# A change to a kernel

A Trainium2 kernel in raw Bass. Each change is traced through the code before it is run; then its result is given, and at the end why.

## The inputs

From the reference program:

~~~python
D_MODEL = 1024
BATCH = 1
SEQ = 128
DEPTH = 1
DEC_BATCH = 1
DEC_SEQ = 512
PAST_LEN = 128
GRID_W = 64
HR = 4
DK_R = 128
DV_R = 128
RET_CHUNK = 64
HG = 4
DK_G = 64
DV_G = 128
GATE_RANK = 16
GLA_TAU = 16.0
GLA_CHUNK = 16
MIX_W = HR * DV_R + HG * DV_G
IN_SIZES = (HR * DK_R, HR * DK_R, HR * DV_R, HR * DV_R,
            HG * DK_G, HG * DK_G, HG * DV_G, HG * DV_G,
            GATE_RANK, GATE_RANK)
IN_COLS = sum(IN_SIZES)
N_GROUPS = 4
EXPERTS_PER_GROUP = 8
N_EXPERTS = N_GROUPS * EXPERTS_PER_GROUP
TOP_K_INNER = 2
D_EXPERT = 256
ROPE_BASE = 10000.0
EPS = 1e-6
kernel_name = 'hybrid_retention_gla_hmoe_diffusion_step'
~~~

The reference program's inputs, by name, type and shape:

~~~text
x_prompt: float32 [1, 128, 1024]
x_sample: float32 [1, 512, 1024]
state_ret_fwd: float32 [1, 1, 4, 128, 128]
state_ret_bwd: float32 [1, 1, 4, 128, 128]
state_gla_fwd: float32 [1, 1, 4, 64, 128]
state_gla_bwd: float32 [1, 1, 4, 64, 128]
c: float32 [1, 1024]
c_ctx: float32 [1024]
w_ada: float32 [1, 1024, 6144]
b_ada: float32 [1, 6144]
norm1_w: float32 [1, 1024]
w_in: float32 [1, 1024, 3616]
ret_decay_fwd: float32 [1, 4]
ret_decay_bwd: float32 [1, 4]
ret_norm_w: float32 [1, 512]
gla_gate_w_fwd: float32 [1, 16, 256]
gla_gate_b_fwd: float32 [1, 256]
gla_gate_w_bwd: float32 [1, 16, 256]
gla_gate_b_bwd: float32 [1, 256]
gla_norm_w: float32 [1, 512]
w_out: float32 [1, 1024, 1024]
norm2_w: float32 [1, 1024]
router_group_w: float32 [1, 1024, 4]
router_group_b: float32 [1, 4]
router_expert_w: float32 [1, 1024, 32]
router_expert_b: float32 [1, 32]
expert_w_gate: float32 [1, 32, 1024, 256]
expert_w_up: float32 [1, 32, 1024, 256]
expert_w_down: float32 [1, 32, 256, 1024]
final_norm_w: float32 [1024]
~~~

## The kernel

This version passes the check below. Parts that the changes do not touch are left out, as marked.

~~~python
from contextlib import ExitStack
import concourse.bass as bass
from concourse import mybir
P = 128
D = 1024
KC = D // P
N_LAT = 512
N_CTX = 128
T = N_LAT + N_CTX
TILES = T // P
CTX = TILES - 1
LT = N_LAT // P
HEADS = 4
GLA_DK = 64
GRID_W = 64
RANK = 16
NE = 32
NG = 4
# ... lines 19 to 21 left out
SLOTS = 64
MAX_OVER = 19
BLOCKS = NE + MAX_OVER
EARLY = 3
NOWHERE = 65536
EPS = 1e-6
ITEM = 256
UNIT = KC * ITEM
RING = 4
# ... lines 31 to 64 left out
AX = mybir.AxisListType.X
class Steps:
    def __init__(self, sem, order):
        self.sem, self.order, self.n = sem, list(order), 0
    def done(self, ins, key):
        assert self.order[self.n] == key, (self.order[self.n], key)
        self.n += 1
        ins.then_inc(self.sem, 1)
    def wait(self, eng, key):
        eng.wait_ge(self.sem, self.order.index(key) + 1)
# ... lines 75 to 95 left out
def plan_banks():
    jobs = [("mr",)]
    jobs += [job for job in START if job[0] != "ada"]
    for i, (name, _, w) in enumerate(IN_ITEMS):
# ... lines 100 to 108 left out
        if name == "glr":
            jobs += [("z", d, g, part) for d in range(2) for g in range(2) for part in ("lat", "ctx")]
        n = i - LEVEL_AFTER
        if 0 <= n <= len(LEVELS):
            jobs += [("lev", n, m, a) for m in range(len(LEV_TILES)) for a in range(2)]
        if i == CARRY_AFTER + 1:
            jobs += [("kT", d, g) for d in range(2) for g in range(2)]
# ... lines 116 to 130 stand in the diff
             ("o", "g", 1), ("rs", 0, 2), ("rs", 0, 3), ("T", "g", 0),
             ("o", "g", 2), ("rst", 0), ("rst", 1), ("T", "g", 1),
             ("o", "g", 3), ("T", "g", 2), ("o", "r", "ctx")] + [("rs", 1, s) for s in range(LT)]
    order += [("T", "g", 3), ("o", "r", 0)]
    for h in range(1, HEADS):
        order += [("rs", h + 1, s) for s in range(LT) if h + 1 < HEADS] + [("T", "r", "ctx" if h == 1 else h - 2), ("o", "r", h)]
# ... lines 137 to 139 left out
def build(nc, inp, outs):
# ... lines 141 to 144 left out
    JOBS, LOADS = plan_banks(), plan_loads()
# ... lines 146 to 148 left out
    with ExitStack() as ctx:
# ... lines 150 to 162 left out
        X = xf.rearrange("p (t c) -> p t c", t=TILES)
        G = sb("attention", [P, 5 * 4 * T])
        ident = sb("ident", [P, P])
        onorm = [sb(f"onorm{n}", [P, 4, P]) for n in range(2)]
        idx = sb("slot_tokens", [SLOTS, BLOCKS], I32)
        idxc = [sb("slot_tokens_now", [SLOTS, 1], I32)]
        sidx = sb("slot_rows", [P, BLOCKS], I32)
        sidxc = [sb("slot_rows_now", [P, 1], I32)]
        ss_part = sb("context_squares", [P, 1])
# ... lines 172 to 176 left out
        S = sb("small", [P, 1000])
# ... lines 178 to 189 left out
        ring = [W[:, u * UNIT:(u + 1) * UNIT] for u in range(RING)]
# ... lines 191 to 204 left out
        hT = H[:, :].rearrange("p (k t) -> p k t", k=KC)
# ... lines 206 to 228 left out
        hnT = G[:, 0:D].rearrange("p (k t) -> p k t", k=KC)
        mt = [G[:, (1 + n) * D:(2 + n) * D] for n in range(2)]
        hn = [G[:, (3 + n) * D:(4 + n) * D] for n in range(2)]
        a2b = [G[:, (5 + n) * D:(6 + n) * D] for n in range(2)]
        g1b = [G[:, (7 + n) * D:(8 + n) * D] for n in range(2)]
        b2b = [G[:, (9 + n) * D:(10 + n) * D] for n in range(2)]
        rtw = G[:, 11 * D:11 * D + KC * 36].rearrange("p (k n) -> p k n", k=KC)
        rk0 = 11 * D + KC * 36
        kones, ktri = G[:, rk0:rk0 + P], G[:, rk0 + P:rk0 + 2 * P]
# ... lines 238 to 243 stand in the diff
        exb += [G[:, 5 * D:11 * D]]
        exd = [v[:, 2 * UNIT:3 * UNIT].rearrange("p (j n) -> p j n", j=FC) for v in exb]
        exgu = [v[:, 0:2 * UNIT].rearrange("p (a k f) -> p a k f", a=2, k=KC) for v in exb]
        xg = [G[0:SLOTS, n * D:(n + 1) * D] for n in range(TOKS)]
        xte = [G[:, 3 * D + n * 512:3 * D + (n + 1) * 512].rearrange("p (k s) -> p k s", k=KC) for n in range(2)]
        yb = [G[:, 4 * D + n * 512:4 * D + (n + 1) * 512] for n in range(2)]
# ... lines 250 to 257 left out
        modr = small(P)
# ... lines 259 to 264 left out
        ss, rstd = small(TILES), small(TILES)
        lg = small(2, HEADS)
# ... lines 267 to 305 left out
        def bk(job):
            return bank[where(job)[0]]
        def is_filled(eng, job):
            b, turn = where(job)
            eng.wait_ge(filled[b], turn + 1)
        def is_drained(eng, job):
            b, turn = where(job)
            eng.wait_ge(drained[b], turn + 1)
        def drains(ins, job):
            ins.then_inc(drained[where(job)[0]], 1)
        landed = [sem(f"ring{n}_landed") for n in range(RING)]
# ... lines 317 to 326 left out
        s_bc, s_rt, s_fin = sem("norm2_rows_landed"), sem("router_landed"), sem("final_rows_landed")
# ... lines 328 to 330 left out
        dve_order = []
# ... lines 332 to 361 left out
        for job, block in plan_outputs():
# ... lines 363 to 372 left out
            elif job == ("rs", "ctx"):
                dve_order += ["cmask"]
            elif job == ("rkT",):
                dve_order += ["kdec"]
            elif job[0] == "rs" and job[2] == LT - 1:
                dve_order += [("rm", job[1])]
            if job == ("T", "r", 2):
# ... lines 380 to 385 stand in the diff
        act_order += [("ss2", t) for t in range(CTX)] + ["ss2part", ("ss2", CTX), "rexp"]
        pool_order += [("rs2", t) for t in range(TILES)]
        dve = Steps(sem("vector_steps"), dve_order)
        act = Steps(sem("scalar_steps"), act_order)
# ... lines 390 to 421 left out
        def load_ready(eng, n):
            eng.wait_ge(landed[n % RING], 16 * (n // RING + 1))
# ... lines 424 to 443 left out
        def _(sp):
            for n in range(len(LOADS)):
# ... lines 446 to 448 left out
                sp.dma_start(dst, src).then_inc(landed[n % RING], 16)
# ... lines 450 to 457 left out
            def mod_rows(m, dst):
                for cond in range(2):
                    sp.dma_start(dst[cond], mod_dram[cond:cond + 1, m * D:(m + 1) * D].partition_broadcast(P)).then_inc(s_bc, 16)
            sp.wait_ge(s_sums, 32 * 4)
            for cond in range(2):
                sp.dma_start(modr[cond * 32:(cond + 1) * 32, :], mod_raw[cond:cond + 1, :].rearrange("a (c n) -> (a c) n", n=P)
                             ).then_inc(s_modr, 16)
            dve.wait(sp, "modr")
            for cond in range(2):
                sp.dma_start(mod_dram[cond:cond + 1, 2 * D:6 * D].rearrange("a (c n) -> (a c) n", n=P),
                               modr[cond * 32:(cond + 1) * 32, :]).then_inc(s_modw, 16)
            is_filled(sp, ("o", "g", HEADS - 1))
# ... lines 470 to 477 stand in the diff
            is_filled(sp, ("o", "r", HEADS - 2))
            mod_rows(4, a2b)
            is_drained(sp, ("T", "r", HEADS - 1))
            sp.wait_ge(s_out, 16 * 2)
# ... lines 482 to 484 left out
            for cond, dst in enumerate((g2l, g2d)):
                for half in range(2):
                    sp.dma_start(dst[half * SLOTS:(half + 1) * SLOTS, :],
                                 mod_dram[cond:cond + 1, 5 * D + half * 512:5 * D + (half + 1) * 512].partition_broadcast(SLOTS)
                                 ).then_inc(s_g2, 16)
            load_used(sp, len(LOADS) - 1)
            load_gate_up(3, 3, gu_landed[3])
# ... lines 492 to 501 stand in the diff
            load_down(6, 6, dn_landed[6])
            for e in range(WEIGHTS, NE):
                b = e % WEIGHTS
                sp.wait_ge(gu_filled, e - WEIGHTS + 1)
# ... lines 506 to 535 left out
        def _(pool):
            chain = [0]
            def link(ins):
                chain[0] += 1
                ins.then_inc(pool_chain, 1)
                pool.wait_ge(pool_chain, chain[0])
            pool_done(nc.gpsimd.memset(cS32, 0.0), "cS32")
            pool.dma_start(modr[0:2 * KC, :], b_ada[0, 0:2 * D].rearrange("(k p) -> k p", p=P)).then_inc(s_row, 16)
            pool.dma_start(modr[2 * KC:3 * KC, :], norm1_w[0].rearrange("(k p) -> k p", p=P)).then_inc(s_row, 16)
# ... lines 545 to 556 left out
            for d, v in enumerate((rdf, rdb)):
                pool.dma_start(lg[:, d, :], v[0:1, :].partition_broadcast(P)).then_inc(s_cols, 16)
# ... lines 559 to 585 left out
            for i, (name, _, w) in enumerate(IN_ITEMS):
                if name in ("rq", "rk"):
                    for c in range(2):
                        a, h = ("rq", "rk").index(name), 2 * ((i - 3) % 2) + c
                        n = 2 * (i - 3) + c
                        is_drained(pool, ("p", i, c, "lat"))
# ... lines 592 to 642 left out
            dve.wait(pool, "idx")
# ... lines 644 to 675 left out
        def _(sc):
            chain = [0]
            def link(ins):
                chain[0] += 1
                ins.then_inc(act_chain, 1)
                sc.wait_ge(act_chain, chain[0])
# ... lines 682 to 694 left out
            def turned_half(t):
                job = ("xT", t, 0)
                is_filled(sc, job)
                drains(f(hT[:, 0:4, t * P:(t + 1) * P], bk(job)[:, :].rearrange("p (k t) -> p k t", k=4), ACT.Copy), job)
# ... lines 699 to 707 left out
            for t in range(TILES):
                is_drained(sc, ("xT", t, 0))
                is_drained(sc, ("xT", t, 1))
# ... lines 711 to 734 left out
            for i, (name, _, w) in enumerate(IN_ITEMS):
                if i in SUMS_READ:
                    read_sums(SUMS_READ[i])
                if name in ("gv", "rv"):
                    off = (512 if name == "gv" else 0) + ITEM * ((i - 7) % 2)
                    for t in range(TILES):
                        is_filled(sc, ("v", i, t))
                        drains(f(vv[:, t, off:off + ITEM], bk(("v", i, t))[:, 0:ITEM], ACT.Copy), ("v", i, t))
                else:
                    for c in range(max(1, w // P)):
                        n = 2 * (i - 3) + c
                        for part, lo, hi in (("lat", 0, N_LAT), ("ctx", N_LAT, T)):
# ... lines 747 to 749 left out
                            if name == "gq":
                                drains(f(gqk[:, 0, c, lo:hi], src, ACT.Copy, scale=GLA_DK ** -0.5), job)
                            elif name == "gk":
                                drains(f(gqk[:, 1, c, lo:hi], src, ACT.Copy), job)
                            elif name == "glr":
                                drains(f(glrT[:, lo:hi], src[0:2 * RANK, :], ACT.Copy), job)
                            elif name in ("rq", "rk"):
                                a, h = ("rq", "rk").index(name), 2 * ((i - 3) % 2) + c
                                s = float(P) ** -0.5 if a else 1.0
                                if part == "lat":
# ... lines 760 to 765 left out
                                    drains(f(raw[n % 2], src, ACT.Copy, scale=s), job)
                                else:
                                    drains(f(rqk[:, a, h, lo:hi], src, ACT.Copy, scale=s), job)
                            else:
                                h = 2 * ((i - 11) % 2) + c + (4 if name == "gr" else 0)
                                if i == 11 and c == 0 and part == "lat":
                                    is_drained(sc, ("rot", 6, 1))
                                    dve.wait(sc, ("strip", HEADS - 1))
                                drains(f(gates[:, h, lo:hi], src, ACT.Silu), job)
# ... lines 775 to 800 left out
                if i == CARRY_AFTER + 1:
                    for d in range(2):
                        for g in range(2):
                            job = ("kT", d, g)
                            is_filled(sc, job)
                            drains(f(kTok[:, 4 * d:4 * d + 4, g, :], bk(job)[:, :].rearrange("p (n c) -> p n c", n=4),
# ... lines 807 to 813 left out
            for d, v in enumerate((new_gf, new_gb)):
                is_drained(sc, ("gu", d, 0))
                sc.dma_start(v[0, 0].rearrange("(g a) d e -> (a d) g e", a=2), gsout[:, d]).then_inc(s_gout, 16)
            for job, b in plan_outputs():
# ... lines 818 to 821 left out
                if job[0] == "o":
                    if b[0] == "r" and b[1] != "ctx" and b[1] < HEADS - 1:
                        query_tables(b[1] + 1)
                    if b == ("r", HEADS - 1):
                        dve.wait(sc, ("rm", HEADS - 1))
                        pool_s.wait(sc, ("qd", HEADS - 1))
                        for t in range(TILES):
                            sc.dma_start(X[:, t, :], xs[t * P:(t + 1) * P, :] if t < LT else x_prompt[0]).then_inc(s_x2[t], 16)
# ... lines 830 to 832 left out
                    else:
                        is_filled(sc, job)
                        if BLOCKS_OUT.index(b):
                            dve.wait(sc, ("ms", BLOCKS_OUT[BLOCKS_OUT.index(b) - 1]))
                        src = bk(job)[:, :].rearrange("p (a e) -> p a e", a=4)
                    act.done(f(sq, src, ACT.Square), ("sq", b))
                if job[0] == "rst":
                    d = job[1]
                    is_filled(sc, job)
# ... lines 842 to 867 stand in the diff
                f(xg[e], none[0:SLOTS, 0:1].to_broadcast([SLOTS, D]), ACT.Copy).then_inc(tokens_zero, 1)
            dve.wait(sc, "diffs")
            act.done(f(rdiff, rdiff, ACT.Exp), "rexp")
            def turned_tokens(e, n, free):
# ... lines 872 to 895 left out
            for t in range(TILES):
                sc.wait_ge(x3_ready, t + 1)
                f(yp[t][:, D:2 * D], xe[t], ACT.Square, accum_out=ss[:, t:t + 1]).then_inc(ss3_ready, 1)
        @block.vector
        def _(dv):
            chain = [0]
            def link(ins):
                chain[0] += 1
                ins.then_inc(dve_chain, 1)
                dv.wait_ge(dve_chain, chain[0])
            v = nc.vector
            def mean_square(out, total, n):
                return v.tensor_scalar(out, total, 1.0 / n, EPS, ALU.mult, ALU.add)
            dv.wait_ge(s_ident, 32)
            def turned_half(t):
                job = ("xT", t, 1)
                is_filled(dv, job)
                drains(v.tensor_copy(hT[:, 4:KC, t * P:(t + 1) * P], bk(job)[:, :].rearrange("p (k t) -> p k t", k=4)), job)
            def modulation(m):
# ... lines 915 to 918 left out
                drains(ins, job)
            for t in range(TILES):
                act.wait(dv, ("ss", t))
# ... lines 922 to 924 left out
                if t == 2:
                    is_filled(dv, ("mr",))
                    drains(v.tensor_copy(first_mod_rows[0], bk(("mr",))[:, :]), ("mr",))
                    is_filled(dv, ("bT",))
                    drains(v.tensor_copy(bn.rearrange("p m k -> p (m k)"), bk(("bT",))[:, 0:3 * KC]), ("bT",))
# ... lines 930 to 932 left out
            is_drained(dv, ("bT",))
# ... lines 934 to 940 left out
            is_drained(dv, ("mT", 1))
# ... lines 942 to 944 left out
            for t in range(TILES):
                is_drained(dv, ("xT", t, 0))
                is_drained(dv, ("xT", t, 1))
# ... lines 948 to 951 left out
            def level_scores(n):
                for m, (t0, t1) in enumerate(LEV_TILES):
                    for a in range(2):
# ... lines 955 to 959 left out
                        if n == 0:
                            drains(v.tensor_copy(dst, src), job)
                        else:
                            mask = masks[n - 1].bitcast(U32).unsqueeze(1).unsqueeze(1).to_broadcast([P, t1 - t0, 2, P])
                            if (m, a) == (0, 0):
                                is_drained(dv, ("lev", n - 1, 2, 1))
                            drains(v.copy_predicated(dst, mask, src), job)
# ... lines 967 to 985 left out
            for i, (name, _, w) in enumerate(IN_ITEMS):
                if name == "glr":
                    dv.wait_ge(s_cols, 16 * 6)
                    for d in range(2):
                        for g in range(2):
                            for part, lo, hi in (("lat", 0, N_LAT), ("ctx", N_LAT, T)):
# ... lines 992 to 994 left out
                                drains(ins, job)
                    is_drained(dv, ("z", 1, 1, "ctx"))
# ... lines 997 to 1008 left out
                if rots_after(i, 0) is not None or i in (3, 4, 5, 6):
                    for c in range(2):
# ... lines 1011 to 1018 left out
                        drains(v.tensor_tensor(rqk[:, a, h, 0:N_LAT], rqk[:, a, h, 0:N_LAT], rsin, ALU.add), job)
                        is_drained(dv, job)
# ... lines 1021 to 1043 left out
                if i == CARRY_AFTER + 1:
                    dv.wait_ge(s_gs0, 32)
                    for n in range(4):
                        for d in range(2):
# ... lines 1048 to 1050 left out
                            if n == 0:
                                drains(v.tensor_copy(gsout[:, d], src), job)
                                continue
                            t = (n - 1, LT - n)[d]
                            if n >= 2:
                                is_drained(dv, ("gu", d, n - 1))
                            link(v.scalar_tensor_tensor(gst[:, d, n, 0], gst[:, d, n - 1, 0], dec[:, 2 * d, t:t + 1], src[:, 0],
                                                        ALU.mult, ALU.add))
                            drains(v.scalar_tensor_tensor(gst[:, d, n, 1], gst[:, d, n - 1, 1], dec[:, 2 * d + 1, t:t + 1],
# ... lines 1060 to 1062 left out
            def centre(b):
# ... lines 1064 to 1071 left out
                drains(v.memset(marks[:, n:n + 1], 0.0), job)
            def squares(b):
                act.wait(dv, ("sq", b))
                if BLOCKS_OUT.index(b):
                    dve.wait(dv, ("on", BLOCKS_OUT[BLOCKS_OUT.index(b) - 1]))
                link(v.tensor_reduce(st2, sq, AX, ALU.add))
                dve.done(mean_square(st2, st2, P), ("ms", b))
            def scaled(b):
# ... lines 1080 to 1082 left out
                if b[0] == "g":
# ... lines 1084 to 1086 left out
                    drains(v.memset(marks[:, n:n + 1], 0.0), ("o", *b))
                else:
                    dve.done(v.tensor_tensor(o, o, roots, ALU.mult), ("on", b))
            def gate_block(b):
# ... lines 1091 to 1093 left out
                if b[1] == "ctx":
# ... lines 1095 to 1097 left out
                    drains(ins, job)
                else:
                    h = h0 + b[1]
                    drains(v.scalar_tensor_tensor(hT[:, h, 0:N_LAT], bk(job)[:, :], nw[:, h:h + 1], gates[:, h, 0:N_LAT],
                                                  ALU.mult, ALU.mult), job)
            for job, b in plan_outputs():
                if job[0] == "o":
                    n = BLOCKS_OUT.index(b)
                    if n:
                        scaled(BLOCKS_OUT[n - 1])
                    if b[0] == "r":
                        centre(b)
                    squares(b)
                elif job[0] == "T":
                    if job == ("T", "r", 2):
                        scaled(BLOCKS_OUT[-1])
                    gate_block(b)
                    if job == ("T", "g", 0):
                        dv.wait_ge(s_mrow, 16 * 4)
                        dv.wait_ge(s_modr, 16 * 2)
                        link(v.tensor_tensor(modr[0:64, :], modr[0:64, :], brow[0:64, :], ALU.add))
# ... lines 1119 to 1121 left out
                elif job == ("rs", "ctx"):
                    is_filled(dv, job)
                    drains(v.tensor_tensor(cmask, bk(job)[:, :].rearrange("p (h t) -> p h t", h=HEADS),
                                           strips[:, :, N_LAT - P:N_LAT], ALU.mult), job)
                    is_drained(dv, job)
                    dve.done(v.memset(st3[:, 0:1], 0.0), "cmask")
                elif job == ("rkT",):
# ... lines 1129 to 1133 left out
                    drains(v.memset(st3[:, 1:2], 0.0), job)
                    dve.done(v.memset(st3[:, 2:3], 0.0), "kdec")
                elif job[0] == "rs":
# ... lines 1137 to 1143 left out
                    drains(v.tensor_tensor(rmask[h][:, s], bk(job)[:, :], strips[:, h, x0:x0 + N_LAT], ALU.mult), job)
                    if s == LT - 1:
                        is_drained(dv, job)
                        dve.done(v.memset(st3[:, 3:4], 0.0), ("rm", h))
# ... lines 1148 to 1153 stand in the diff
                low = kiota[:, C_LOW - C_IOTA:C_LOW - C_IOTA + n].unsqueeze(1).to_broadcast([P, t1 - t0, n])
                up = kiota[:, 0:n].unsqueeze(1).to_broadcast([P, t1 - t0, n])
                m, eq, i = rows(m, t0, t1), rows(eq, t0, t1), rows(i, t0, t1)
                link(v.tensor_reduce(m, x, AX, ALU.max))
                link(v.tensor_tensor(eq, x, m.unsqueeze(2).to_broadcast([P, t1 - t0, n]), ALU.is_equal))
# ... lines 1159 to 1167 left out
            def choose(t0, t1, part):
                nt = t1 - t0
                shape = [P, nt, NG, EPG]
                def by_group(x):
                    return rows(x, t0, t1).unsqueeze(3).to_broadcast(shape)
                def by_expert(x):
                    return rows(x, t0, t1).unsqueeze(2).to_broadcast(shape)
                gl, el = lgt[:, t0:t1, 0:NG], lgt[:, t0:t1, NG:].rearrange("p t (g j) -> p t g j", g=NG)
                group_max(gl, g_max, g_hot, g_at, t0, t1, NG)
                link(v.tensor_tensor(rows(em, t0, t1), el, by_group(g_hot), ALU.mult))
                link(v.tensor_reduce(rows(es, t0, t1), rows(em, t0, t1).rearrange("p t g j -> p t j g"), AX, ALU.add))
                group_max(rows(es, t0, t1), m1, hot1, at1, t0, t1, EPG)
                link(v.scalar_tensor_tensor(rows(es2, t0, t1), rows(hot1, t0, t1), -3.0e38, rows(es, t0, t1), ALU.mult, ALU.add))
                group_max(rows(es2, t0, t1), m2, hot2, at2, t0, t1, EPG)
                link(v.tensor_tensor(rows(both, t0, t1), rows(hot1, t0, t1), rows(hot2, t0, t1), ALU.add))
                o = rows(oo, t0, t1).rearrange("p t (g j) -> p t g j", g=NG)
                dve.done(v.tensor_tensor(o, by_group(g_hot), by_expert(both), ALU.mult), ("OO", part))
                for k, h in enumerate((hot1, hot2)):
                    o = hot[:, k, t0:t1].rearrange("p t (g j) -> p t g j", g=NG)
                    link(v.tensor_tensor(o, by_group(g_hot), by_expert(h), ALU.mult))
                link(v.tensor_tensor(gat_hot[:, :, t0:t1], hot[:, :, t0:t1],
                                     gat[:, :, t0:t1].unsqueeze(3).to_broadcast([P, 2, nt, NE]), ALU.mult))
                link(v.tensor_tensor(rows(gd, t0, t1), gl, rows(g_max, t0, t1).unsqueeze(2).to_broadcast([P, nt, NG]), ALU.subtract))
                diff = v.tensor_tensor(rdiff[:, TILES * NG + t0:TILES * NG + t1], rows(m2, t0, t1), rows(m1, t0, t1), ALU.subtract)
                if t1 == TILES:
                    dve.done(diff, "diffs")
                else:
                    link(diff)
            products = picked.rearrange("p (k t e) -> p k t e", k=2, e=NE)
            pick_p = rsmall(2, TILES)
            def place_picks(t0, t1, part):
# ... lines 1199 to 1207 left out
                else:
                    drains(ins, job)
            for t in range(TILES):
                cond = int(t == CTX)
                for n in range(4):
                    job = ("mix", t, n)
                    cc = slice(n * ITEM, (n + 1) * ITEM)
                    is_filled(dv, job)
                    drains(v.tensor_tensor(mt[t % 2][:, cc], bk(job)[:, 0:ITEM], g1b[cond][:, cc], ALU.mult), job)
                    if t == CTX:
# ... lines 1218 to 1226 stand in the diff
                    dve.done(v.tensor_tensor(X[:, t, :], X[:, t, :], mt[t % 2], ALU.add), ("x2", t))
# ... lines 1228 to 1258 stand in the diff
            sca = kiota[:, C_SCA - C_IOTA:C_SCA - C_IOTA + 2 * TILES].rearrange("p (k t) -> p k t", k=2)
            dv.wait_ge(s_hnw[0], 16 * 3)
            link(v.tensor_tensor(sca_w_hot[:, :, :, 0:NE], hot, spread(sca, NE), ALU.mult))
            act.wait(dv, "rexp")
            gs, den, p2 = rsmall(TILES), rsmall(TILES), rdiff[:, TILES * NG:]
            link(v.tensor_reduce(gs, gd, AX, ALU.add))
            job = ("idx",)
            is_filled(dv, job)
            dve.done(v.tensor_scalar(idx[:, 0:NE], bk(job)[0:SLOTS, 0:NE], float(NOWHERE), None, ALU.add), "idx")
            drains(v.tensor_scalar(den, p2, 1.0, None, ALU.add), job)
            is_drained(dv, job)
# ... lines 1270 to 1279 left out
            drains(v.tensor_reduce(n_ov, steps, AX, ALU.add), ("pos", 1))
            is_drained(dv, ("pos", 1))
# ... lines 1282 to 1288 left out
            drains(v.tensor_copy(wslot[:, 0:NE], bk(job)[:, NE:2 * NE]), job)
            is_drained(dv, job)
# ... lines 1291 to 1373 left out
            def mean_squares(t):
                dv.wait_ge(ss3_ready, t + 1)
                mean_square(rstd[:, t:t + 1], ss[:, t:t + 1], D).then_inc(ms3_ready, 1)
            def final_rows(t):
                dv.wait_ge(rs3_ready, t + 1)
                v.scalar_tensor_tensor(xe[t], xe[t], rstd[:, t:t + 1], fnb, ALU.mult, ALU.mult).then_inc(yo_ready, 1)
# ... lines 1380 to 1393 left out
        def _(te):
            order = [0]
            def starts(job):
                assert JOBS[order[0]] == job, (JOBS[order[0]], job)
                order[0] += 1
                b, turn = where(job)
                if turn:
                    te.wait_ge(drained[b], turn)
                return bank[b]
            def fills(ins, job):
                ins.then_inc(filled[where(job)[0]], 1)
            mm, tr = nc.tensor.matmul, nc.tensor.transpose
            def keep_warm(n):
                for _ in range(n):
                    mm(mod_ps[:, :].rearrange("p (a c) -> p a c", a=4), ident[:, :], ident[:, :].unsqueeze(1).to_broadcast([P, 4, P]),
                       start=True, stop=True)
            mr = [starts(("mr",)), mod_ps]
            act.wait(te, "cS32")
            for job in START:
# ... lines 1413 to 1432 left out
                elif job[0] == "xT":
                    _, t, half = job
# ... lines 1435 to 1465 left out
            def rotate(i, c):
                job = ("rot", i, c)
                is_drained(te, ("p", i, c, "lat"))
# ... lines 1469 to 1472 left out
            def columns_ready(k, part):
                (act if k % 2 else dve).wait(te, ("hT", k, part))
            for i, (name, _, w) in enumerate(IN_ITEMS):
                n = LOADS.index(("in", i))
                load_ready(te, n)
                wt = ring[n % RING][:, 0:KC * w].rearrange("p (k c) -> p k c", k=KC)
# ... lines 1479 to 1501 left out
                if name == "glr":
                    te.wait_ge(s_gate, 32)
                    is_drained(te, ("p", i, 0, "ctx"))
                    is_drained(te, ("p", i, 0, "lat"))
# ... lines 1506 to 1525 left out
                if i == CARRY_AFTER + 1:
# ... lines 1527 to 1535 left out
                    for n in range(4):
                        for d in range(2):
                            if n == 0:
                                is_drained(te, ("kT", d, 0))
                                is_drained(te, ("kT", d, 1))
# ... lines 1541 to 1549 left out
            def first_mix(n, chunks):
                wt = ring[LOADS.index(("out", n)) % RING].rearrange("p (k c) -> p k c", k=KC)
# ... lines 1552 to 1554 left out
            for job, b in plan_outputs():
                if job == ("o", "g", 0):
                    other_modulations(rest_after(len(IN_ITEMS) - 1)[-1])
                if job == ("o", "g", 0):
                    te.wait_ge(s_gs0, 32)
                    for d in range(2):
                        is_drained(te, ("gu", d, 3))
# ... lines 1562 to 1602 left out
                else:
                    h = b[1]
                    for t in range(LT):
                        o, tt = ps[:, t * P:(t + 1) * P], slice(t * P, (t + 1) * P)
                        for s in range(LT):
                            mm(o, rmask[h][:, s, tt], vv[:, s, h * P:(h + 1) * P], start=(s == 0), stop=False)
# ... lines 1609 to 1614 stand in the diff
                        is_drained(te, ("T", "g", h))
                    for n in range(4):
                        load_ready(te, LOADS.index(("out", n)))
                        first_mix(n, [4, 5])
                elif job == ("o", "r", HEADS - 1):
                    is_drained(te, ("T", "r", 0))
                    is_drained(te, ("T", "r", 1))
                    for n in range(4):
                        first_mix(n, [6, 7, 0, 1])
                elif job == ("T", "r", HEADS - 1):
                    is_drained(te, ("T", "r", 2))
                    for n in range(4):
                        first_mix(n, [2])
# ... lines 1628 to 1658 stand in the diff
                          start=False, stop=last)
            dve.wait(te, ("OO", 0))
            ps = starts(("pos", 0))
            mm(ps[:, 0:EARLY * NE], ktri, oo[:, 0:EARLY].rearrange("p t e -> p (t e)"), start=True, stop=False)
# ... lines 1663 to 1676 stand in the diff
                ins = counts(ps[:, (s + 1 - EARLY) * NE:], s + 1, TILES + 1, s, s == CTX)
            fills(ins, ("pos", 1))
            keep_warm(1)
            dve.wait(te, "onehots")
            ps = starts(("idx",))
# ... lines 1682 to 1694 left out
            for j in JOBS[-NB1:]:
                is_drained(te, j)
# ... lines 1697 to 1714 left out
            def turn_hidden(e, n, free):
# ... lines 1716 to 1718 left out
                tr(bank[6 + n][:, 0:P], hid[n], ident[:, :]).then_inc(hid_turned, 1)
# ... lines 1720 to 1772 left out
def host_constants():
# ... lines 1774 to 1778 left out
    half, quarter = P // 2, P // 4
# ... lines 1780 to 1787 left out
    pos = np.stack([(t // GRID_W).astype(f), (t % GRID_W).astype(f)])
# ... lines 1789 to 1808 left out
    for half in range(2):
# ... lines 1810 to 1831 left out
    arrays, ins = {}, []
# ... lines 1833 to 1840 left out
~~~

## The check

Each version is built for the chip and then run in the instruction-level simulator with its race detector on. The run must end, and the outputs must be finite and agree with the reference within bounds. A version can fail by a data race, a semaphore race, a deadlock, NaN or inf, wrong values, a read of memory that it has not written, or a refusal by the build. The simulator fills memory that was never written with NaN and refuses most reads of bytes that still belong to an earlier tile.

## Change 1, to the kernel above

~~~diff
--- before.py
+++ after.py
@@ -116,15 +116,17 @@
             jobs += [("gu", d, n) for n in range(4) for d in range(2)]
     for job, _ in plan_outputs():
         jobs += [job]
+        if job == ("T", "g", 3):
+            jobs += [("cols",)]
         if job == ("T", "r", 1):
             jobs += [("mix", 0, n) for n in range(4)]
-    for t in range(TILES):
-        if t:
-            jobs += [("mix", t, n) for n in range(4)]
-        if t >= 1:
-            jobs += [("hT", t - 1, 0), ("hT", t - 1, 1), ("lg", t - 1)]
-    jobs += [("pos", 0), ("hT", CTX, 0), ("hT", CTX, 1), ("lg", CTX)]
-    jobs += [("pos", 1), ("idx",), ("sidx",)]
+    for t in range(1, CTX):
+        jobs += [("mix", t, n) for n in range(4)]
+        if t == 1:
+            jobs += [("lbias",)]
+        jobs += [("hT", t - 1, 0), ("hT", t - 1, 1), ("lg", t - 1)]
+    jobs += [("mix", CTX, n) for n in range(3)] + [("hT", LT - 1, 0), ("hT", LT - 1, 1), ("mix", CTX, 3), ("lg", LT - 1)]
+    jobs += [("hT", CTX, 0), ("hT", CTX, 1), ("pos", 0), ("lg", CTX), ("pos", 1), ("idx",), ("sidx",)]
     return jobs
 def plan_outputs():
     order = [("o", "g", "ctx"), ("rs", "ctx"), ("rkT",), ("o", "g", 0), ("rs", 0, 0), ("rs", 0, 1), ("T", "g", "ctx"),
@@ -238,6 +240,10 @@
         kiota = G[:, rk0 + 2 * P:rk0 + 2 * P + C_ALL - C_IOTA]
         rbias = G[:, rk0 + 400:rk0 + 436]
         lgt = G[:, rk0 + 440:rk0 + 440 + TILES * 36].rearrange("p (t n) -> p t n", t=TILES)
+        rtm0 = rk0 + 440 + TILES * 36
+        rtm = [G[:, rtm0 + n * KC * 36:rtm0 + (n + 1) * KC * 36].rearrange("p (k n) -> p k n", k=KC) for n in range(2)]
+        mod_cols = S[:, 416:480].rearrange("p (a m k) -> p a m k", a=2, m=4)
+        shift_sum, logit_bias = (S[:, n:n + 72].rearrange("p (a n) -> p a n", a=2) for n in (480, 656))
         g2l, g2d = (onorm[n][:, :, :].rearrange("p a e -> p (a e)") for n in range(2))
         g2s = [A[:, 9 * UNIT + n * 512:9 * UNIT + (n + 1) * 512] for n in range(2)]
         exb = [A[:, n * 3 * UNIT:(n + 1) * 3 * UNIT] for n in range(3)] + [B[:, n * 3 * UNIT:(n + 1) * 3 * UNIT] for n in range(3)]
@@ -380,6 +386,7 @@
                 dve_order += [("on", BLOCKS_OUT[-1])]
             if job == ("T", "g", 0):
                 dve_order += ["modr"]
+        dve_order += ["shift_sum", "rtm"]
         dve_order += [k for t in range(CTX) for k in (("x2", t), ("ms2", t), ("hn", t))]
         dve_order += [("OO", 0)] + [("x2", CTX, n) for n in range(4)] + [("ms2", CTX), ("hn", CTX)]
         dve_order += [("OO", 1), "diffs", "onehots", "idx", "rowhots", "sidx", "overhots", "dest"]
@@ -470,8 +477,8 @@
             sp.wait_ge(s_modw, 32)
             mod_rows(2, g1b)
             mod_rows(3, b2b)
-            sp.dma_start(rtw[:, :, 0:NG], rgw[0].rearrange("(p k) n -> p k n", k=KC)).then_inc(s_rt, 16)
-            sp.dma_start(rtw[:, :, NG:NG + NE], rew[0].rearrange("(p k) n -> p k n", k=KC)).then_inc(s_rt, 16)
+            sp.dma_start(rtw[:, :, 0:NG], rgw[0].rearrange("(k p) n -> p k n", p=P)).then_inc(s_rt, 16)
+            sp.dma_start(rtw[:, :, NG:NG + NE], rew[0].rearrange("(k p) n -> p k n", p=P)).then_inc(s_rt, 16)
             sp.dma_start(G[:, rk0:rk0 + C_ALL - C_ONES], consts[:, C_ONES:C_ALL]).then_inc(s_rt, 16)
             sp.dma_start(rbias[:, 0:NG], rgb[0:1, :].partition_broadcast(P)).then_inc(s_rt, 16)
             sp.dma_start(rbias[:, NG:NG + NE], reb[0:1, :].partition_broadcast(P)).then_inc(s_rt, 16)
@@ -492,10 +499,12 @@
             load_down(3, 3, dn_landed[3])
             dve.wait(sp, ("hn", LT - 1))
             sp.wait_ge(x2_written, 16 * LT)
+            is_filled(sp, ("hT", LT - 1, 1))
             load_gate_up(4, 4, gu_landed[4])
             load_down(4, 4, dn_landed[4])
             dve.wait(sp, ("hn", CTX))
             sp.wait_ge(x2_written_ctx, 16)
+            is_filled(sp, ("hT", CTX, 1))
             load_gate_up(5, 5, gu_landed[5])
             load_down(5, 5, dn_landed[5])
             load_gate_up(6, 6, gu_landed[6])
@@ -842,26 +851,31 @@
                     drains(f(rsout[:, d], bk(job)[:, :].rearrange("p (h e) -> p h e", h=HEADS), ACT.Copy), job)
                     is_drained(sc, job)
                     sc.dma_start((new_rf, new_rb)[d][0, 0].rearrange("h d e -> d h e"), rsout[:, d]).then_inc(s_out, 16)
-            for t in range(TILES):
-                if t >= 2:
-                    dve.wait(sc, ("hn", t - 2))
-                if t < CTX:
-                    dve.wait(sc, ("x2", t))
-                    act.done(f(mt[t % 2], X[:, t, :], ACT.Square, accum_out=ss[:, t:t + 1]), ("ss2", t))
-                else:
-                    dve.wait(sc, ("x2", t, 2))
-                    act.done(f(mt[t % 2][:, 0:3 * ITEM], X[:, t, 0:3 * ITEM], ACT.Square, accum_out=ss_part[:, :]), "ss2part")
-                    dve.wait(sc, ("x2", t, 3))
-                    act.done(f(mt[t % 2][:, 3 * ITEM:], X[:, t, 3 * ITEM:], ACT.Square, accum_out=ss[:, t:t + 1]), ("ss2", t))
+            def hn_out(t):
                 dve.wait(sc, ("hn", t))
                 sc.dma_start(hn_dram[t * P:(t + 1) * P, :].rearrange("t d -> t d"), hn[t % 2]).then_inc(s_hnw[t % 2], 16)
                 sc.dma_start(x2_dram[t * P:(t + 1) * P, :], X[:, t, :]).then_inc(x2_written if t < LT else x2_written_ctx, 16)
+            def turned_rows(t):
                 for half in range(2):
                     job = ("hT", t, half)
                     is_filled(sc, job)
                     if t >= 1:
                         is_filled(sc, ("lg", t - 1))
                     drains(f(hnT[:, 4 * half:4 * half + 4, :], bk(job)[:, :].rearrange("p (k t) -> p k t", k=4), ACT.Copy), job)
+            for t in range(CTX):
+                if t >= 2:
+                    dve.wait(sc, ("hn", t - 2))
+                dve.wait(sc, ("x2", t))
+                act.done(f(mt[t % 2], X[:, t, :], ACT.Square, accum_out=ss[:, t:t + 1]), ("ss2", t))
+                hn_out(t)
+                turned_rows(t)
+            spare = mt[(CTX + 1) % 2]
+            dve.wait(sc, ("x2", CTX, 2))
+            act.done(f(spare[:, 0:3 * ITEM], X[:, CTX, 0:3 * ITEM], ACT.Square, accum_out=ss_part[:, :]), "ss2part")
+            dve.wait(sc, ("x2", CTX, 3))
+            act.done(f(spare[:, 3 * ITEM:], X[:, CTX, 3 * ITEM:], ACT.Square, accum_out=ss[:, CTX:CTX + 1]), ("ss2", CTX))
+            turned_rows(CTX)
+            hn_out(CTX)
             is_filled(sc, ("lg", CTX))
             sc.wait_ge(none_set, 1)
             for e in range(TOKS):
@@ -1148,6 +1162,23 @@
             dv.wait_ge(s_bc, 16 * 6)
             dv.wait_ge(s_rt, 16 * 5)
             dv.wait_ge(s_modw, 32)
+            is_filled(dv, ("cols",))
+            drains(v.tensor_copy(mod_cols, bk(("cols",))[:, 0:64].rearrange("p (a m k) -> p a m k", a=2, m=4)), ("cols",))
+            is_drained(dv, ("cols",))
+            for cond in range(2):
+                link(v.tensor_tensor(rtm[cond], rtw, mod_cols[:, cond, 1].unsqueeze(2).to_broadcast([P, KC, 36]), ALU.mult))
+            for cond in range(2):
+                ins = v.tensor_reduce(shift_sum[:, cond], rtm[cond].rearrange("p k n -> p n k"), AX, ALU.add)
+            dve.done(ins, "shift_sum")
+            dve.wait(dv, "shift_sum")
+            for cond in range(2):
+                ins = v.tensor_tensor(rtm[cond], rtw, mod_cols[:, cond, 2].unsqueeze(2).to_broadcast([P, KC, 36]), ALU.mult)
+            dve.done(ins, "rtm")
+            def logits(t):
+                job = ("lg", t)
+                is_filled(dv, job)
+                drains(v.scalar_tensor_tensor(lgt[:, t, :], bk(job)[:, 0:36], rstd[:, t:t + 1], logit_bias[:, int(t == CTX)],
+                                              ALU.mult, ALU.add), job)
             def rows(x, t0, t1):
                 return x[:, t0:t1]
             def group_max(x, m, eq, i, t0, t1, n):
@@ -1218,9 +1249,8 @@
                         dv.wait_ge(s_x2[t], 16)
                         is_drained(dv, job)
                         dve.done(v.tensor_tensor(X[:, t, cc], X[:, t, cc], mt[t % 2][:, cc], ALU.add), ("x2", t, n))
-                    if t == CTX and n == 2:
-                        act.wait(dv, "ss2part")
-                        link(mean_square(ss_part[:, :], ss_part[:, :], D))
+                        dve.wait(dv, ("x2", t, n))
+                        link(v.tensor_tensor(mt[t % 2][:, cc], X[:, t, cc], a2b[cond][:, cc], ALU.mult))
                 if t < CTX:
                     is_drained(dv, job)
                     dv.wait_ge(s_x2[t], 16)
@@ -1228,31 +1258,38 @@
                     act.wait(dv, ("ss2", t))
                     dve.done(mean_square(rstd[:, t:t + 1], ss[:, t:t + 1], D), ("ms2", t))
                 else:
+                    act.wait(dv, "ss2part")
+                    link(mean_square(ss_part[:, :], ss_part[:, :], D))
                     act.wait(dv, ("ss2", t))
                     dve.done(v.scalar_tensor_tensor(rstd[:, t:t + 1], ss[:, t:t + 1], 1.0 / D, ss_part[:, :], ALU.mult, ALU.add),
                              ("ms2", t))
                 pool_s.wait(dv, ("rs2", t))
-                link(v.scalar_tensor_tensor(mt[t % 2], X[:, t, :], rstd[:, t:t + 1], a2b[cond], ALU.mult, ALU.mult))
+                o, b2 = hn[t % 2].rearrange("p (k j) -> p k j", k=KC), b2b[cond].rearrange("p (j k) -> p k j", k=KC)
+                scaled_x = mt[t % 2].rearrange("p (j k) -> p k j", k=KC)
+                if t < CTX:
+                    link(v.scalar_tensor_tensor(mt[t % 2], X[:, t, :], rstd[:, t:t + 1], a2b[cond], ALU.mult, ALU.mult))
                 if t >= 2:
-                    is_filled(dv, ("hT", t - 2, 1))
                     dv.wait_ge(s_hnw[t % 2], 16 * (t // 2))
-                o = hn[t % 2].rearrange("p (k j) -> p k j", k=KC)
-                dve.done(v.tensor_tensor(o, mt[t % 2].rearrange("p (j k) -> p k j", k=KC),
-                                         b2b[cond].rearrange("p (j k) -> p k j", k=KC), ALU.add), ("hn", t))
+                if t < CTX:
+                    dve.done(v.tensor_tensor(o, scaled_x, b2, ALU.add), ("hn", t))
+                else:
+                    dve.done(v.scalar_tensor_tensor(o, scaled_x, rstd[:, t:t + 1], b2, ALU.mult, ALU.add), ("hn", t))
+                if t == 1:
+                    job = ("lbias",)
+                    is_filled(dv, job)
+                    drains(v.tensor_tensor(logit_bias, bk(job)[:, 0:72].rearrange("p (a n) -> p a n", a=2),
+                                           rbias.unsqueeze(1).to_broadcast([P, 2, 36]), ALU.add), job)
+                    is_drained(dv, job)
                 if t >= 1:
-                    job = ("lg", t - 1)
-                    is_filled(dv, job)
-                    drains(v.tensor_tensor(lgt[:, t - 1, :], bk(job)[:, 0:36], rbias, ALU.add), job)
+                    logits(t - 1)
                     if t == EARLY:
-                        is_drained(dv, job)
+                        is_drained(dv, ("lg", t - 1))
                         choose(0, EARLY, 0)
+            logits(CTX)
+            is_drained(dv, ("lg", CTX))
+            choose(EARLY, TILES, 1)
             dv.wait_ge(s_hnw[1], 16 * 2)
             place_picks(0, EARLY, 0)
-            job = ("lg", CTX)
-            is_filled(dv, job)
-            drains(v.tensor_tensor(lgt[:, CTX, :], bk(job)[:, 0:36], rbias, ALU.add), job)
-            is_drained(dv, job)
-            choose(EARLY, TILES, 1)
             place_picks(EARLY, TILES, 1)
             def spread(x, n):
                 return x.unsqueeze(3).to_broadcast([P, 2, TILES, n])
@@ -1609,6 +1646,10 @@
                         for d in range(2):
                             ins = mm(o, qd[d][:, tt], rstate[:, d, h, :], start=False, stop=(d == 1))
                 fills(ins, job)
+                if job == ("T", "g", 3):
+                    dve.wait(te, "modr")
+                    ps = starts(("cols",))
+                    fills(tr(ps[:, 0:64], modr[0:64, :], ident[0:64, 0:64]), ("cols",))
                 if job == ("T", "r", 1):
                     first = [starts(("mix", 0, n)) for n in range(4)]
                     for h in range(HEADS):
@@ -1628,31 +1669,44 @@
                     is_drained(te, ("T", "r", 3))
                     for n in range(4):
                         fills(first_mix(n, [3]), ("mix", 0, n))
-            def router(t):
-                dve.wait(te, ("hn", t))
+            def turn_rows(t):
                 for half in range(2):
+                    dve.wait(te, ("x2", t) if t < CTX else ("x2", t, 2 * half + 1))
                     ps = starts(("hT", t, half))
                     for k in range(4 * half, 4 * half + 4):
-                        ins = tr(ps[:, (k % 4) * P:(k % 4 + 1) * P], hn[t % 2][:, k * P:(k + 1) * P], ident[:, :])
+                        ins = tr(ps[:, (k % 4) * P:(k % 4 + 1) * P], X[:, t, k * P:(k + 1) * P], ident[:, :])
                     fills(ins, ("hT", t, half))
-                te.wait_ge(s_rt, 16 * 5)
+            def logits(t):
+                dve.wait(te, "rtm")
                 ps = starts(("lg", t))
                 for half in range(2):
                     is_drained(te, ("hT", t, half))
+                    for k in range(4 * half, 4 * half + 4):
+                        ins = mm(ps[:, 0:36], hnT[:, k, :], rtm[int(t == CTX)][:, k, :], start=(k == 0), stop=(k == KC - 1))
+                fills(ins, ("lg", t))
+            def mix(t, n):
+                ld = LOADS.index(("out", n))
+                load_ready(te, ld)
+                wt = ring[ld % RING].rearrange("p (k c) -> p k c", k=KC)
+                ps = starts(("mix", t, n))
                 for k in range(KC):
-                    ins = mm(ps[:, 0:36], hnT[:, k, :], rtw[:, k, :], start=(k == 0), stop=(k == KC - 1))
-                fills(ins, ("lg", t))
-            for t in range(TILES):
-                for n in range(4 if t else 0):
-                    ld = LOADS.index(("out", n))
-                    load_ready(te, ld)
-                    wt = ring[ld % RING].rearrange("p (k c) -> p k c", k=KC)
-                    ps = starts(("mix", t, n))
-                    for k in range(KC):
-                        ins = mm(ps[:, 0:ITEM], hT[:, k, t * P:(t + 1) * P], wt[:, k, :], start=(k == 0), stop=(k == KC - 1))
-                    fills(ins, ("mix", t, n))
-                if t >= 1:
-                    router(t - 1)
+                    ins = mm(ps[:, 0:ITEM], hT[:, k, t * P:(t + 1) * P], wt[:, k, :], start=(k == 0), stop=(k == KC - 1))
+                fills(ins, ("mix", t, n))
+            for t in range(1, CTX):
+                for n in range(4):
+                    mix(t, n)
+                if t == 1:
+                    dve.wait(te, "shift_sum")
+                    ps = starts(("lbias",))
+                    fills(mm(ps[:, 0:72].rearrange("p (a n) -> p a n", a=2), kones, shift_sum, start=True, stop=True), ("lbias",))
+                turn_rows(t - 1)
+                logits(t - 1)
+            for n in range(3):
+                mix(CTX, n)
+            turn_rows(LT - 1)
+            mix(CTX, 3)
+            logits(LT - 1)
+            turn_rows(CTX)
             def counts(ps, t0, t1, s, last):
                 n = t1 - t0
                 return mm(ps[:, 0:n * NE].rearrange("p (t e) -> p t e", e=NE), kones, oo[:, s].unsqueeze(1).to_broadcast([P, n, NE]),
@@ -1663,14 +1717,13 @@
             for s in range(EARLY - 1):
                 ins = counts(ps[:, (s + 1) * NE:], s + 1, EARLY, s, s == EARLY - 2)
             fills(ins, ("pos", 0))
-            keep_warm(2)
-            router(CTX)
+            logits(CTX)
             ps = starts(("pos", 1))
             n = TILES - EARLY
             for s in range(EARLY):
                 mm(ps[:, 0:(n + 1) * NE].rearrange("p (t e) -> p t e", e=NE), kones, oo[:, s].unsqueeze(1).to_broadcast([P, n + 1, NE]),
                    start=(s == 0), stop=False)
-            keep_warm(4)
+            keep_warm(3)
             dve.wait(te, ("OO", 1))
             mm(ps[:, 0:n * NE], ktri, oo[:, EARLY:].rearrange("p t e -> p (t e)"), start=False, stop=False)
             for s in range(EARLY, TILES):
~~~

### Trace

1. Hunks in diff order.
- `plan_banks`: adds job `("cols",)` straight after `("T","g",3)` and `("lbias",)` after the mixes of t=1; reorders the CTX jobs.
- Names: `rtm` (two blocks of 288 columns in G), `mod_cols` S[416:480], `shift_sum` S[480:552], `logit_bias` S[656:728].
- `dve_order`: adds "shift_sum" and "rtm".
- SP: router weights loaded as `(k p)`; two `is_filled` waits before the weight loads 4 and 5.
- Scalar: `hn_out` and `turned_rows` split; CTX uses `spare`.
- Vector: drains `cols`, builds `rtm` twice, `logits(t)`, `lbias` drain, CTX path through a prescaled `mt`.
- Tensor: transpose of `modr` into `cols`; turns X instead of hn; `logits` uses `rtm`; `keep_warm` counts changed.

2. Does the algebra hold? Row cond*32+c of `modr` holds 128 features of chunk c of modulations 2..5, as the DMA into `mod_dram[..., 2*D:6*D]` shows. The transpose gives column (a, m, k) with a=2, m=4, k=8, which is 64. m=1 is row 3, the one loaded into `b2b`; m=2 is row 4, the one loaded into `a2b`. The feature on partition p is k*128+p, and `rtw` now uses `(k p)`. The logit becomes rstd·(x·a2·W) + Σ b2·W + bias. `kones` sums `shift_sum` over partitions. The two forms agree.

3. Does `rtm` fit? rk0 = 11264+288 = 11552; rtm0 = 11552+440+180 = 12172; the end is 12172+576 = 12748, below 5·4·640 = 12800. What the left-out lines place in S at 416..728 cannot be judged here.

4. Is `rtm` rewritten too early? The reduces read it, the second one carries "shift_sum", and `dve.wait(dv, "shift_sum")` comes before the second multiply. The Trainium skill gives the VectorE queue as strict FIFO, so the first reduce finishes no later. The first pair of multiplies is linked. On the tensor side, `dve.wait(te, "shift_sum")` follows a vector wait on `s_rt` at 80, so `kones` has landed.

5. Do the PE starts match JOBS? Late part: mix(1,0..3), lbias, hT0, hT0, lg0; mix(2), hT1, lg1; mix(3), hT2, lg2; then mix(4,0..2), hT3 twice, mix(4,3), lg3, hT4 twice, pos0, lg4, pos1. The tensor code issues exactly these. `cols` is started after `fills(ins, ("T","g",3))`, also in list order. The assertion in `starts` is satisfied.

6. Who drains `cols`, and when? PE fills it once "modr" is done, which the vector engine reaches at `job == ("T", "g", 0)`, earlier than T g 3. The fill is therefore possible. The only drain is `drains(v.tensor_copy(mod_cols, ...), ("cols",))`. It stands after the whole vector loop `for job, b in plan_outputs()` and after `dv.wait_ge(s_bc, 16 * 6)`. s_bc gets 32 per `mod_rows`, so 96 needs rows 2, 3 and 4, and SP issues `mod_rows(4, a2b)` only after `is_filled(sp, ("o", "r", HEADS - 2))`, which is ("o","r",2).

7. How many jobs start between `cols` and ("o","r",2)? From `plan_outputs`: T g 3, cols (0), o r 0 (1), rs 2,0..3 (2-5), T r ctx (6), o r 1 (7), rs 3,0..3 (8-11), T r 0 (12), o r 2 (13). PSUM has 8 banks per partition. `keep_warm` and the modulations use `mod_ps`, taken apart from `starts(("mr",))`, which suggests seven in rotation.

8. Does PE stop? `starts` does `te.wait_ge(drained[b], turn)` before it reuses a bank. If the banks rotate over seven, ("o","r",1) takes the bank of `cols`; over eight, ("rs",3,0) does. Either wait needs the drain of `cols`. The vector engine can reach that drain only after `centre` and `squares` for ("r",1), ("r",2) and ("r",3), all of which need later fills from PE. SP's row 4 also needs ("o","r",2) filled. The cycle is: PE waits for the drain of `cols`; vector waits for the fill of a later output block; that fill comes after PE's blocked start in its own program order.

9. Could `where` avoid this? Its body is left out and the diff does not change it, so it has no case written for "cols". It returns (bank, turn) from a job in a static list. Can the passing program's long holders show another rule? The four ("mix",0,n) banks are started after T r 1 and filled after T r 3. Only o r 3, T r 2 and T r 3 come in between, which makes 4+3 = 7 jobs open at most. That fits a plain rotation over seven and needs no reserved bank. An allocator that skips held banks is not visible.

10. Could another drain raise the same counter? `drained[b]` is raised once per job that used the bank. All earlier jobs of that bank are counted in `turn`, so the missing one can only be that of `cols`.

11. Is `lbias` of the same kind? It follows mix(1,3). The vector engine drains it after ("hn",1). With seven banks the jobs after it are hT0 twice, lg0, mix(2,0..2), and then mix(2,3) wants its bank. Drain of `lbias` needs "hn" 1, i.e. x2 1, `ss2` 1 and its root. ACT gets to `ss2` 1 after `turned_rows(0)`, whose hT 0 is filled before mix(2). No cycle arises.

12. CTX path: vector writes scaled x into mt[0], while ACT's squares go to `spare` = mt[1]. mt[1] was last read for hn 3, and ACT waited for ("hn",3) in `hn_out(3)`. The final `hn` write waits `s_hnw[0]` at 32, the writes of tiles 0 and 2. `turned_rows(CTX)` waits for lg 3, which PE fills after mix(CTX,3); ACT has finished both squares by then, so vector can proceed. This closes.

13. X is now read by PE transposes. SP overwrites its memory with weight loads 4 and 5 only after `is_filled(sp, ("hT", LT - 1, 1))` and `is_filled(sp, ("hT", CTX, 1))`, so that reuse is ordered.

14. Weighing: the arithmetic, the `rtm` space and the late ordering hold. The early-started `cols` bank, drained only after all the output blocks, blocks PE in the middle of those blocks on every schedule if banks rotate. The residual doubt is the unseen `where`. The forecast is a deadlock, met at about ("o","r",1), before any output is complete.

Verdict before the run: it deadlocks (chance of passing: 17 in 100).

### Result

The version deadlocked.

~~~text
DeadlockException: Deadlock detected!
simulate(): machine quiescent with 47 timeline(s) still parked — deadlock:
  core 0 I-1239: parked on SemWait { wait: SyncWait { sync_type: semaphore, id: 154, ant_name: Some("vector_steps"), wait_mode: sem_ge_imm, wait_value: Some(76), wait_reg: None }, receive_overhead_ns: 8 }
  core 0 I-152: parked on SemWait { wait: SyncWait { sync_type: semaphore, id: 106, ant_name: Some("bank6_filled"), wait_mode: sem_ge_imm, wait_value: Some(27), wait_reg: None }, receive_overhead_ns: 0 }
  core 0 I-2531: parked on SemWait { wait: SyncWait { sync_type: semaphore, id: 100, ant_name: Some("bank0_filled"), wait_mode: sem_ge_imm, wait_value: Some(27), wait_reg: None }, receive_overhead_ns: 11 }
  core 0 I-4662: parked on SemWait { wait: SyncWait { sync_type: semaphore, id: 107, ant_name: Some("bank0_drained"), wait_mode: sem_ge_imm, wait_value: Some(26), wait_reg: None }, receive_overhead_ns: 29 }
[cut]
~~~

## Trying a fix

Step 8 found this fault. Rotation over seven fits every number: `cols` is bank0 turn 25, ("o","r",1) waits for `bank0_drained` 26 and fills to 27, and ("o","r",2), six jobs later, is `bank6_filled` 27, likely SP's wait. The message is cut. Both the fill and the drain must follow tile 0's mixes.

~~~diff
--- before.py
+++ after.py
@@ -117,8 +117,7 @@
     for job, _ in plan_outputs():
         jobs += [job]
-        if job == ("T", "g", 3):
-            jobs += [("cols",)]
         if job == ("T", "r", 1):
             jobs += [("mix", 0, n) for n in range(4)]
+    jobs += [("cols",)]
     for t in range(1, CTX):
         jobs += [("mix", t, n) for n in range(4)]
@@ -387,6 +386,6 @@
             if job == ("T", "g", 0):
                 dve_order += ["modr"]
-        dve_order += ["shift_sum", "rtm"]
-        dve_order += [k for t in range(CTX) for k in (("x2", t), ("ms2", t), ("hn", t))]
+        dve_order += [("x2", 0), ("ms2", 0), ("hn", 0), "shift_sum", "rtm"]
+        dve_order += [k for t in range(1, CTX) for k in (("x2", t), ("ms2", t), ("hn", t))]
         dve_order += [("OO", 0)] + [("x2", CTX, n) for n in range(4)] + [("ms2", CTX), ("hn", CTX)]
         dve_order += [("OO", 1), "diffs", "onehots", "idx", "rowhots", "sidx", "overhots", "dest"]
@@ -1163,16 +1162,17 @@
             dv.wait_ge(s_rt, 16 * 5)
             dv.wait_ge(s_modw, 32)
-            is_filled(dv, ("cols",))
-            drains(v.tensor_copy(mod_cols, bk(("cols",))[:, 0:64].rearrange("p (a m k) -> p a m k", a=2, m=4)), ("cols",))
-            is_drained(dv, ("cols",))
-            for cond in range(2):
-                link(v.tensor_tensor(rtm[cond], rtw, mod_cols[:, cond, 1].unsqueeze(2).to_broadcast([P, KC, 36]), ALU.mult))
-            for cond in range(2):
-                ins = v.tensor_reduce(shift_sum[:, cond], rtm[cond].rearrange("p k n -> p n k"), AX, ALU.add)
-            dve.done(ins, "shift_sum")
-            dve.wait(dv, "shift_sum")
-            for cond in range(2):
-                ins = v.tensor_tensor(rtm[cond], rtw, mod_cols[:, cond, 2].unsqueeze(2).to_broadcast([P, KC, 36]), ALU.mult)
-            dve.done(ins, "rtm")
+            def router_weights():
+                is_filled(dv, ("cols",))
+                drains(v.tensor_copy(mod_cols, bk(("cols",))[:, 0:64].rearrange("p (a m k) -> p a m k", a=2, m=4)), ("cols",))
+                is_drained(dv, ("cols",))
+                for cond in range(2):
+                    link(v.tensor_tensor(rtm[cond], rtw, mod_cols[:, cond, 1].unsqueeze(2).to_broadcast([P, KC, 36]), ALU.mult))
+                for cond in range(2):
+                    ins = v.tensor_reduce(shift_sum[:, cond], rtm[cond].rearrange("p k n -> p n k"), AX, ALU.add)
+                dve.done(ins, "shift_sum")
+                dve.wait(dv, "shift_sum")
+                for cond in range(2):
+                    ins = v.tensor_tensor(rtm[cond], rtw, mod_cols[:, cond, 2].unsqueeze(2).to_broadcast([P, KC, 36]), ALU.mult)
+                dve.done(ins, "rtm")
             def logits(t):
                 job = ("lg", t)
@@ -1275,4 +1275,6 @@
                 else:
                     dve.done(v.scalar_tensor_tensor(o, scaled_x, rstd[:, t:t + 1], b2, ALU.mult, ALU.add), ("hn", t))
+                if t == 0:
+                    router_weights()
                 if t == 1:
                     job = ("lbias",)
@@ -1647,8 +1649,4 @@
                             ins = mm(o, qd[d][:, tt], rstate[:, d, h, :], start=False, stop=(d == 1))
                 fills(ins, job)
-                if job == ("T", "g", 3):
-                    dve.wait(te, "modr")
-                    ps = starts(("cols",))
-                    fills(tr(ps[:, 0:64], modr[0:64, :], ident[0:64, 0:64]), ("cols",))
                 if job == ("T", "r", 1):
                     first = [starts(("mix", 0, n)) for n in range(4)]
@@ -1693,4 +1691,7 @@
                     ins = mm(ps[:, 0:ITEM], hT[:, k, t * P:(t + 1) * P], wt[:, k, :], start=(k == 0), stop=(k == KC - 1))
                 fills(ins, ("mix", t, n))
+            dve.wait(te, "modr")
+            ps = starts(("cols",))
+            fills(tr(ps[:, 0:64], modr[0:64, :], ident[0:64, 0:64]), ("cols",))
             for t in range(1, CTX):
                 for n in range(4):
~~~

`cols` now likely takes the bank of ("mix", 0, 0), which the vector engine drains before `router_weights()`. "shift_sum" and "rtm" then need no later fill, so `lbias` and ("lg", 0) can proceed. The output blocks regain the passing rotation, and the list, start order and `dve_order` agree. The main risks are that `modr` is overwritten before this later transpose, or that the unseen layout of S overlaps the new names, which the deadlock would have hidden. Chance of passing: 70 in 100.

The patched version passed the check.

The run confirms that the deadlock is gone and `modr` is intact at the later transpose; it was not run on a chip. The patch cures the cycle; it gives up the early transpose and the building of `rtm` ahead of tile 0. "Both the fill and the drain must follow" is false: a drain in the vector's output loop, after its work on ("T","g",3) and before its wait for ("o","r",1), would also break this cycle. "fits every number" is too wide: `vector_steps` 76 was never counted.

## Why change 1 failed

The deciding rule comes from the code: a bank's next job waits in `starts` for the previous job's drain. Before the change the printed drains of the output jobs stood in the output loops, at the job's own turn or, for the `("o", "g", ...)` blocks, at the next `"o"` turn in `scaled`, and the four held mixes left just enough banks for the three output jobs between their start and their fill. The semaphore waits are in the program, so a chip would hang too (not run); the Trainium skill lists an unsatisfiable set of waits as a cause of hangs.

The trace in hindsight. The verdict before the run was right. Steps 6 to 8 decided it: the late drain, the count to `("o","r",2)`, and `("o","r",1)` on the bank of `cols` under seven banks. Steps 7 to 9 rested on the unseen body of `where`; the bank counters fit the plain rotation over seven, and the patched version, placed by that rotation, passed. One false phrase stands in step 14: "before any output is complete". The stores to `new_gf` and `new_gb` are issued before the scalar engine's output loop, and those to `new_rf` and `new_rb` at the `rst` jobs, ahead of `("T","g",3)`. Four state outputs are therefore issued before the stall, and nothing in the cycle holds them back.

To carry over. When a job is added to a static PSUM bank rotation, count forward to the next job on the same bank and check that no wait ahead of the new job's fill or drain, in its engine's program order, depends on that later job or on the jobs started after it, directly or through another engine.
